# A change to a kernel

A Trainium2 kernel in raw Bass. Each change is traced through the code before it is run; then its result is given, and at the end why.

## The inputs

From the reference program:

~~~python
D_MODEL = 1024
BATCH = 1
SEQ = 1024
DEPTH = 1
CHUNK = 128
A_WIDTH = D_MODEL
A_GROUPS = 8
A_GROUP_DIM = A_WIDTH // A_GROUPS
N_HEADS = 16
HEAD_DIM = 64
B_WIDTH = N_HEADS * HEAD_DIM
DILATED_PATTERNS = ((128, 1), (512, 4), (2048, 16))
BLOCK = 128
N_BRANCHES = 2
EPS = 1e-6
NEG_INF = -1e30
IN_COLS = 3 * A_WIDTH + 4 * B_WIDTH + N_BRANCHES * D_MODEL
DEPTH_2 = 2
N_A = DEPTH_2 // 2
N_B = DEPTH_2 - N_A
EXPAND = 2
D_INNER = EXPAND * D_MODEL
SSM_HEAD_DIM = 64
SSM_HEADS = D_INNER // SSM_HEAD_DIM
N_GROUPS = 4
HEADS_PER_GROUP = SSM_HEADS // N_GROUPS
D_STATE = 128
CONV_K = 4
CONV_DIM = D_INNER + 2 * N_GROUPS * D_STATE
IN_PROJ_DIM = 2 * D_INNER + 2 * N_GROUPS * D_STATE + SSM_HEADS
DT_MIN = 0.001
DT_MAX = 0.1
SB_HEAD_DIM = 64
SB_HEADS = D_MODEL // SB_HEAD_DIM
SB_WIDTH = SB_HEADS * SB_HEAD_DIM
SB_BLOCK = 128
PLE_DIM = 256
NORM_EPS = 1e-6
_drawn_inputs = setup_inputs
def setup_inputs(seed=0):
    out = dict(first_inputs(seed))
    for name, value in second_inputs(seed + 1).items():
        if name != "x":
            out[name + "_2"] = value
    return out
def setup_inputs(seed=0):
    import zlib
    import numpy as np
    out = dict(_drawn_inputs(seed))
    spreads = {}
    factors = {'g_v': 6.271,
     'm_conv_b_2': 5.911,
     'kv_norm_2': 4.08,
     'k_norm_2': 8.0,
     's_norm_2': 4.242,
     'q_norm_2': 8.0,
     'ple_norm_2': 5.928}
    for name, (base, spread) in spreads.items():
        noise = np.random.default_rng([zlib.crc32(name.encode()), seed]).standard_normal(out[name].shape)
        drawn = base * np.exp(spread * noise) if base else spread * noise
        out[name] = __import__('jax').numpy.asarray(drawn.astype(out[name].dtype))
    for name, factor in factors.items():
        out[name] = (out[name] * factor).astype(out[name].dtype)
    return out
~~~

## The kernel

This version passes the check below. Parts that the changes do not touch are left out, as marked.

~~~python
from contextlib import ExitStack
import numpy as np
import concourse.bass as bass
from concourse import mybir
F32 = mybir.dt.float32
F32R = mybir.dt.float32r
ALU = mybir.AluOpType
ACT = mybir.ActivationFunctionType
P = 128
S = 1024
DM = 1024
KT = DM // P
NC = S // P
H = 512
EPS = 1e-6
HEADS = 16
HD = 64
PAIRS = HEADS // 2
NEG = -1e30
GROUPS = 4
GT = 4
# ... lines 22 to 38 left out
class Kernel:
    def __init__(self, nc, ctx, io):
        self.nc, self.io = nc, io
        self.taken = []
        def sb(name, shape, dt=F32):
            return ctx.enter_context(nc.sbuf_tensor(name, shape, dt))
        self.ones = sb("ones", [P, P])
        self.ident = sb("ident", [P, P])
        self.vec = sb("vec", [P, N_VEC])
        self.eps = sb("eps", [P, 1])
# ... lines 49 to 54 left out
        self.whi = sb("whi", [P, 2, 8, P], F32R)
        self.wlo = sb("wlo", [P, 2, 8, P], F32R)
        self.w_land = [ctx.enter_context(nc.semaphore(f"w_land{s}")) for s in range(2)]
        self.w_hi = ctx.enter_context(nc.semaphore("w_hi"))
        self.w_lo = ctx.enter_context(nc.semaphore("w_lo"))
    def semaphores(self, prefix):
        def sem(name):
            self.taken.append(self.nc.alloc_semaphore(prefix + name))
# ... lines 63 to 68 left out
    def gain(self, name, k):
        return self.vec[:, VEC[name] + k:VEC[name] + k + 1]
# ... lines 71 to 76 left out
        n0, count = FIRST[stage], STAGES[stage]
# ... lines 78 to 82 left out
    def split_hi(self, act, lap, s):
        act.wait_ge(self.w_land[s], 16 * lap + 16)
        act.activation(self.whi[:, s, :, :], self.wraw[:, s, :, :], ACT.Copy).then_inc(self.w_hi, 1)
    def split_lo(self, dve, lap, s):
        dve.wait_ge(self.w_hi, 2 * lap + (s + 1))
        dve.tensor_tensor(self.wlo[:, s, :, :], self.wraw[:, s, :, :],
                          self.whi[:, s, :, :].bitcast(F32), ALU.subtract).then_inc(self.w_lo, 1)
    def products(self, pe, out, s, w0, k, xhi, xlo, half, start, stop):
        cols = slice(half * H, half * H + H)
        pe.matmul(out, self.whi[:, s, w0, :], xhi[:, k, cols], start=start, stop=False)
        pe.matmul(out, self.whi[:, s, w0, :], xlo[:, k, cols], start=False, stop=False)
        return pe.matmul(out, self.wlo[:, s, w0, :], xhi[:, k, cols], start=False, stop=stop)
    def dense(self, pe, out, s, xhi, xlo, x_ready=None):
        for k in range(KT):
            if x_ready is not None:
                pe.wait_ge(x_ready, k + 1)
# ... lines 99 to 104 stand in the diff
            act.activation(xhi[:, k, :], src[:, k, :], ACT.Copy).then_inc(done, 1)
        else:
            act.activation(xhi[:, k, :], src[:, k, :], ACT.Copy, scale=self.gain(gain, k)).then_inc(done, 1)
    def tile_lo(self, dve, xlo, xhi, src, k, gain, hi_done, done):
        dve.wait_ge(hi_done, k + 1)
        high = xhi[:, k, :].bitcast(F32)
        if gain is None:
            dve.tensor_tensor(xlo[:, k, :], src[:, k, :], high, ALU.subtract).then_inc(done, 1)
        else:
            dve.scalar_tensor_tensor(xlo[:, k, :], src[:, k, :], self.gain(gain, k), high,
                                     ALU.mult, ALU.subtract).then_inc(done, 1)
# ... lines 116 to 147 left out
    def norm_root(self, act, sums, features, sums_done, root_done):
        act.wait_ge(sums_done, 1)
        act.activation(self.root[:, :], sums[:, 0:NC], ACT.Sqrt, scale=1.0 / features,
                       bias=self.eps[:, 0:1]).then_inc(root_done, 1)
# ... lines 152 to 165 left out
def stage_v(K, block, D, x_sb, xhi, xlo, vN):
    nc, n0 = K.nc, FIRST["v"]
    with ExitStack() as ctx:
        sem = K.semaphores("v_")
        turned = ctx.enter_context(nc.psum_tensor("v_turned", [P, S], F32))
        sums = ctx.enter_context(nc.psum_tensor("v_sums", [P, H], F32))
        scaled = ctx.enter_context(nc.sbuf_tensor("v_scaled", [P, 2, S], F32))
        x_hi, x_lo, sq_done, acc_done = sem("x_hi"), sem("x_lo"), sem("sq"), sem("acc")
        sums_done, root_done, rtok_done = sem("sums"), sem("root"), sem("rtok")
        spread_done, r_done = sem("spread"), sem("r")
        mm, evac, gelu, vsq, vacc = sem("mm"), sem("evac"), sem("gelu"), sem("vsq"), sem("vacc")
# ... lines 177 to 329 left out
def stage_ug(K, block, before, D, xhi, xlo, vN, yhi, ylo):
    nc, io, n0 = K.nc, K.io, FIRST["ug"]
    ends, steps = before
    with ExitStack() as ctx:
# ... lines 334 to 341 left out
        mm, u_scaled, g_scaled, u_gelu, g_silu = sem("mm"), sem("us"), sem("gs"), sem("gelu"), sem("silu")
        ws_land, bs_land, select_go = sem("ws_land"), sem("bs_land"), sem("select_go")
        wm_done, v_scaled, mix, biased, uy, y_done = sem("wm"), sem("vs"), sem("mix"), sem("biased"), sem("uy"), sem("y")
        y_hi, y_lo = sem("y_hi"), sem("y_lo")
# ... lines 346 to 441 left out
    nc, n0 = K.nc, FIRST["pa"]
# ... lines 443 to 445 left out
        mm, g_scaled, g_sig, m_done, spilled = sem("mm"), sem("gs"), sem("sig"), sem("merged"), sem("spilled")
# ... lines 447 to 502 left out
        return dict(mm=mm, g_scaled=g_scaled, spilled=spilled)
# ... lines 504 to 517 left out
def half_done_slot(c, half):
    return SLOT_OF[(2 * c + half) * KT + KT - 1]
def stage_attention(K, block, before, D, xhi, xlo, stack, out, y_first, gates):
    nc, io = K.nc, K.io
    name = "att"
    n0 = FIRST[name]
    TK, TQ, TV, TG = range(4)
    with ExitStack() as ctx:
        sem = K.semaphores(name + "_")
        sb = lambda n, shape: ctx.enter_context(nc.sbuf_tensor(f"{name}_{n}", shape, F32))
# ... lines 528 to 547 left out
        dn, evac = sem("dn"), sem("evac")
# ... lines 549 to 586 left out
        def _(pool):
# ... lines 588 to 606 left out
            def split(p, c):
                K.split_lo(pool, 2 * p + (n0 // 2 + c // 2), c % 2)
# ... lines 609 to 727 left out
        def _(act):
            def split(p, c):
                if not (isinstance(p, int) and p == 0 and c < 2):
                    act.wait_ge(dn, 8 * p + (2 * c - 2))
                K.split_hi(act, 2 * p + (n0 // 2 + c // 2), c % 2)
# ... lines 733 to 768 left out
            def pair(p, q, more):
                for slot in range(19):
# ... lines 771 to 784 left out
                    if more:
                        if slot == half_done_slot(TK, 1) + 1:
# ... lines 787 to 789 left out
                    if slot == half_done_slot(2, 1) + 1:
                        split(p + 2, 0)
                    if more and slot == 18:
                        high_v(p + 1, 1 - q, 0)
                if more:
                    high_v(p + 1, 1 - q, 1)
                part_y(p, 7)
            split(0, 2)
            high(0, 0, TK)
            split(0, 3)
            high(0, 0, TQ)
            split(1, 0)
            for g in range(2):
# ... lines 803 to 808 stand in the diff
                cols = slice(half * H, half * H + H)
                dve.wait_ge(dn, 8 * p + (2 * c + half + 1))
                if c == TK and not (p == 0):
# ... lines 812 to 815 left out
                if c == TQ and p < PAIRS:
# ... lines 817 to 820 left out
            def low_q(p, q, h):
                dve.wait_ge(q_hi, p + 1)
                rows_h = slice(HD * h, HD * h + HD)
                dve.tensor_tensor(stack[HD - HD * h:P - HD * h, q, h, :], qT[rows_h, :],
                                  stack[rows_h, q, h, :].bitcast(F32), ALU.subtract).then_inc(q_lo, 1)
# ... lines 826 to 836 left out
            def normalise(p, r):
                h, i = ROWS[r]
                dve.wait_ge(ex, 16 * p + (r + 1))
                dve.reciprocal(rinv[:, r:r + 1], rsum[:, r:r + 1]).then_inc(ri, 1)
                dve.wait_ge(ri, 16 * p + (r + 1))
                row = rows[:, ROW_AT[r]:ROW_AT[r] + (i + 1) * P]
                dve.tensor_scalar(row, row, rinv[:, r:r + 1], None, ALU.mult).then_inc(even, 1)
            def low_v(p, q, g):
                dve.wait_ge(v_hi, 2 * p + (g + 1))
                v = pV[:, :].rearrange("p (c d) -> p c d", d=P)
                dve.tensor_tensor(v0[:, 4 * g:4 * g + 4, HD:P], v[:, :, 0:HD],
                                  v0[:, 4 * g:4 * g + 4, 0:HD].bitcast(F32), ALU.subtract)
                dve.tensor_tensor(v1[:, q, 4 * g:4 * g + 4, 0:HD], v[:, :, HD:P],
                                  v1[:, q, 4 * g:4 * g + 4, HD:P].bitcast(F32), ALU.subtract).then_inc(v_lo, 1)
            def low_weights(p, u, g):
# ... lines 852 to 854 left out
                dve.tensor_tensor(w_low[:, n % 2, 0:cols], turned[n % 2][:, 0:cols],
                                  w_high[:, n % 2, 0:cols].bitcast(F32), ALU.subtract).then_inc(t_lo, 1)
            def add_y(p, u):
                h, j = u // 4, BLOCKS[u % 4]
                rows_h = slice(HD * h, HD * h + HD)
                dve.wait_ge(y_part, 8 * p + (u + 1))
                if u == 0:
                    dve.wait_ge(y_free, p + 1)
                dve.tensor_tensor(y_sb[rows_h, 2 * P * j:2 * P * j + 2 * P], pO[rows_h, 0:2 * P],
# ... lines 864 to 875 stand in the diff
                        for half in range(2):
                            if half_done_slot(c, half) + 1 == slot:
                                scale(p + 1, 1 - q, c, half)
                    if more:
# ... lines 880 to 882 left out
                    if more and slot == 18:
                        low_v(p + 1, 1 - q, 0)
                scale(p + 1, 1 - q, 3, 1)
                if more:
# ... lines 887 to 896 left out
                    for h in range(2):
                        low_q(0, 0, h)
            for g in range(2):
# ... lines 900 to 905 stand in the diff
    HALF = KT // 2
    with ExitStack() as ctx:
        sem = K.semaphores("pb_")
        D2, D3, D4 = (ctx.enter_context(nc.psum_tensor(f"pb_D{i}", [P, S], F32)) for i in (2, 3, 4))
        late = [t[:, :] for t in (D, D2, D3, D4)]
# ... lines 911 to 913 left out
        y_hi, y_lo, y_land = sem("y_hi"), sem("y_lo"), [sem(f"y_land{k}") for k in range(HALF)]
        mm, g_scaled, g_sig, prod, m_done, a_land = sem("mm"), sem("gs"), sem("sig"), sem("prod"), sem("merged"), sem("a_land")
# ... lines 916 to 933 left out
        def _(pe):
            def gate_tile(i):
                if i == 0:
                    pe.sem_inc(mm, 1)
                else:
                    pe.wait_ge(K.w_lo, 2 * i + (n0 + 1))
                    pe.wait_ge(g_scaled, i)
                    K.dense(pe, D[:, :], 0, xhi, xlo).then_inc(mm, 1)
            def early_tile(i):
# ... lines 943 to 949 stand in the diff
                    pe.wait_ge(g_scaled, HALF)
                if i == HALF + 1:
                    pe.wait_ge(prod, HALF)
                K.dense(pe, late[i - HALF], i % 2, yhi, ylo).then_inc(mm, 1)
# ... lines 954 to 959 left out
        def _(act):
            def early_tile(i):
                act.wait_ge(g_scaled, i + 1)
                act.activation(gate, gate, ACT.Sigmoid).then_inc(g_sig, 1)
                for s in range(2):
                    act.wait_ge(mm, 2 * i + s + 1)
                    K.split_hi(act, i + (n0 // 2 + 1), s)
            def late_tile(i):
                act.wait_ge(g_land[i % 2], 16 * ((i - HALF) // 2) + 16)
                act.activation(loaded_gate[i % 2], loaded_gate[i % 2], ACT.Sigmoid).then_inc(g_sig, 1)
                act.wait_ge(mm, HALF + i + 1)
                K.split_hi(act, n0 // 2 + HALF + (i - HALF) // 2 + 1, i % 2)
                for n in MERGED_PARTS[i]:
# ... lines 973 to 979 stand in the diff
                K.tile_hi(act, yhi, y, k, None, y_hi)
            for i in range(HALF):
# ... lines 982 to 985 left out
        def _(dve):
# ... lines 987 to 992 left out
            def early_tile(i):
# ... lines 994 to 996 left out
                K.split_lo(dve, i + (n0 // 2 + 1), 0)
                dve.wait_ge(mm, 2 * i + 2)
                merge_tile(i, gate, D2[:, :])
                K.split_lo(dve, i + (n0 // 2 + 1), 1)
            def late_tile(i):
                dve.wait_ge(mm, HALF + i + 1)
                merge_tile(i, loaded_gate[i % 2], late[i - HALF])
                K.split_lo(dve, n0 // 2 + HALF + (i - HALF) // 2 + 1, i % 2)
                for n in MERGED_PARTS[i]:
                    dve.wait_ge(o_hi, n + 1)
                    k = (HALF + n) % KT
# ... lines 1008 to 1014 stand in the diff
                early_tile(i)
            for i in range(HALF, KT):
                late_tile(i)
        return dict(mm=mm, prod=prod, o_lo=o_lo)
SH = 32
GH = SH // GROUPS
# ... lines 1021 to 1027 left out
class Decay:
    def __init__(self, nc, ctx, parts):
        sb = lambda n, shape, dt=F32: ctx.enter_context(nc.sbuf_tensor("decay_" + n, shape, dt))
        self.hi, self.lo, self.gain = parts
        self.tri, self.head, self.expA = sb("tri", [P, P]), sb("head", [P, 2, SH]), sb("expA", [P, SH])
def stage_out(K, block, before, f_sb, xhi, xlo, x_dram, decay):
    nc, io, n0, name = K.nc, K.io, FIRST["out"], "out"
    with ExitStack() as ctx:
        sem = K.semaphores(name + "_")
        D = ctx.enter_context(nc.psum_tensor(name + "_D", [P, 2, S], F32))
        raw = ctx.enter_context(nc.sbuf_tensor("decay_raw", [P, KT, SH], F32))
        mm, added = sem("mm"), sem("added")
        order = [(KT // 2 + i) % KT for i in range(KT)]
        sq_done, acc_done, landed, w_done = sem("sq"), sem("acc"), sem("landed"), sem("w_done")
# ... lines 1042 to 1050 left out
        def _(sp):
            sp.wait_ge(before["mm"], 3 * KT // 2)
            sp.dma_start(raw[:, :, :], io["w_dt"][:, :, :]).then_inc(landed, 16)
            sp.dma_start(decay.head[:, :, :], io["dt_head"][:, :].partition_broadcast(P)).then_inc(landed, 16)
            sp.dma_start(decay.tri[:, :], io["causal"][:, :]).then_inc(landed, 16)
# ... lines 1056 to 1068 left out
        def _(pe):
            for n in range(KT):
# ... lines 1071 to 1082 left out
                elif n < KT - 1:
                    K.dense(pe, D[:, n % 2, :], n % 2, xhi, xlo).then_inc(mm, 1)
# ... lines 1085 to 1111 left out
def stage_ssm(K, block, before, xhi, xlo, f_sb, decay, dt, dte, acum, e_acum, e_end, acum_dram):
    nc, io, n0 = K.nc, K.io, FIRST["ssm"]
    out_mm, out_added, out_acc, x_free, add_tile = before
    with ExitStack() as ctx:
        sem = K.semaphores("ssm_")
        sb = lambda n, shape, dt=F32: ctx.enter_context(nc.sbuf_tensor("ssm_" + n, shape, dt))
        D = ctx.enter_context(nc.psum_tensor("ssm_D", [P, S], F32))
# ... lines 1119 to 1131 left out
        yhi = sb("yhi", [P, GT, S], F32R)
# ... lines 1133 to 1141 left out
        ylo = sb("ylo", [P, GT, S], F32R)
# ... lines 1143 to 1149 left out
        dn, evac = sem("dn"), sem("evac")
# ... lines 1151 to 1156 left out
        silu, yz, y_hi, y_lo = sem("silu"), sem("yz"), sem("y_hi"), sem("y_lo")
# ... lines 1158 to 1161 left out
        x_hi, x_lo, dt_mm, copied, stored = sem("x_hi"), sem("x_lo"), sem("dt_mm"), sem("copied"), sem("stored")
# ... lines 1163 to 1357 left out
        def _(act):
            def split(g, m, outs):
                act.wait_ge(dn, OUTS * g + outs)
                K.split_hi(act, 7 * g + (n0 // 2 + m // 2), m % 2)
# ... lines 1362 to 1399 left out
            def group(g):
# ... lines 1401 to 1446 left out
                for k in range(GT - 1):
                    act.wait_ge(yz_early, 3 * g + (k + 1))
                    high_y(k, slice(0, Y_EARLY)).then_inc(y_hi_early, 1)
                for k in range(GT - 1):
                    act.wait_ge(yz, 4 * g + (k + 1))
                    high_y(k, slice(Y_EARLY, S)).then_inc(y_hi, 1)
# ... lines 1453 to 1456 left out
                high_y(GT - 1, slice(0, S)).then_inc(y_hi, 1)
                square_y(2)
                square_y(GT - 1)
# ... lines 1460 to 1466 stand in the diff
            for g in range(GROUPS):
                group(g)
        @block.vector
        def _(dve):
            def split(g, m):
                K.split_lo(dve, 7 * g + (n0 // 2 + m // 2), m % 2)
            def scale(g, o, dst, half):
                cols = slice(half * H, half * H + H)
                dve.wait_ge(dn, OUTS * g + (o + 1))
# ... lines 1476 to 1481 left out
            def start():
                for k in range(KT):
                    if k == KT - 1:
                        add_tile(dve, k)
                    dve.wait_ge(x_hi, k + 1)
                    dve.scalar_tensor_tensor(xlo[:, k, :], f_sb[:, k, :], decay.gain[:, k:k + 1],
                                             xhi[:, k, :].bitcast(F32), ALU.mult, ALU.subtract).then_inc(x_lo, 1)
# ... lines 1489 to 1583 left out
            def group(g):
# ... lines 1585 to 1611 left out
                for slot in range(10):
# ... lines 1613 to 1623 left out
                    if slot == 7:
                        dve.wait_ge(y_turned, 8 * g + 7)
                        for k in range(GT - 1):
                            gate_y(k, slice(0, Y_EARLY)).then_inc(yz_early, 1)
# ... lines 1628 to 1638 left out
                for k in range(GT - 1):
                    dve.wait_ge(y_hi, 4 * g + (k + 1))
                    low_y(k, late).then_inc(y_lo, 1)
# ... lines 1642 to 1644 left out
                gate_y(GT - 1, slice(0, S)).then_inc(yz, 1)
                split(g, 11)
                dve.wait_ge(y_hi, 4 * g + GT)
                low_y(GT - 1, slice(0, S)).then_inc(y_lo, 1)
# ... lines 1649 to 1660 left out
                for j in range(KT):
                    for half in range(2):
                        cols = slice(half * H, half * H + H)
                        dve.wait_ge(dn, OUTS * g + (20 + 2 * j + half + 1))
                        dve.tensor_tensor(tmp[:, cols], banks[2 * j + half], Rg[:, cols],
# ... lines 1666 to 1672 stand in the diff
            for q in (xd, y_done, y_turned):
                dve.sem_inc(q, 1)
            start()
            for g in range(GROUPS):
                group(g)
        @block.gpsimd
        def _(pool):
            def group(g):
                for c in range(STEPS):
# ... lines 1682 to 1686 left out
                    for b in ([0, 1] if c == 0 else [c + 1] if c + 1 < NC else []):
                        pool.wait_ge(row_land[b % 2], 64 * g + (16 * (b // 2) + 16))
                        pool.sem_inc(select_go, 1)
                        pool.affine_select(out=E[b % 2], in_=E[b % 2], compare_op=ALU.is_ge, fill=NEG, base=0,
# ... lines 1691 to 1696 stand in the diff
                q_parts=16, q_square=16, q_sum=17)
def stage_embed(K, block, xhi, xlo, f_sb, unused):
    nc, io, name = K.nc, K.io, "ple0"
    n0 = FIRST[name]
    KP = 2
    with ExitStack() as ctx:
        sem = K.semaphores(name + "_")
        sb = lambda n, shape, dt=F32: ctx.enter_context(nc.sbuf_tensor(f"{name}_{n}", shape, dt))
        D = ctx.enter_context(nc.psum_tensor(name + "_D", [P, 2, S], F32))
        pP = ctx.enter_context(nc.psum_tensor(name + "_pP", [P, 2, S], F32))
        p_raw, p_hi, p_lo = unused[:, 0:KP, :], sb("p_hi", [P, KP, S], F32R), sb("p_lo", [P, KP, S], F32R)
        w_raw = unused[:, KP:2 * KP, :].rearrange("p a (b m) -> p (a b) m", m=P)
        w_raw = w_raw.rearrange("p (j k) m -> p j k m", k=KP)
        w_hi, w_lo = sb("w_hi", [P, KT, KP, P], F32R), sb("w_lo", [P, KT, KP, P], F32R)
# ... lines 1711 to 1713 left out
        landed, parts, p_lows = sem("landed"), sem("parts"), sem("p_lows")
        mm, pm, scaled, sig, gated, added = sem("mm"), sem("pm"), sem("scaled"), sem("sig"), sem("gated"), sem("added")
        x_hi, x_lo, sq_done, acc_done = sem("x_hi"), sem("x_lo"), sem("sq"), sem("acc")
# ... lines 1717 to 1719 left out
        def sigmoid(act, n):
            s = n % 2
            act.wait_ge(scaled, n + 1)
            act.activation(gate[:, s, :], gate[:, s, :], ACT.Sigmoid).then_inc(sig, 1)
# ... lines 1724 to 1746 left out
        def _(sp):
            sp.dma_start(p_raw[:, :, :], io["pT"][0].rearrange("(k p) t -> p k t", p=P)).then_inc(landed, 16)
            sp.dma_start(w_raw[:, :, :, :], io["w_ple"][0].rearrange("j p k m -> p j k m")).then_inc(landed, 16)
            K.load_ahead(sp, name)
        @block.tensor
        def _(pe):
            def embed(j):
                s = j % 2
                if j >= 2:
                    pe.wait_ge(gated, j - 1)
                for k in range(KP):
                    for half in range(2):
                        cols = slice(half * H, half * H + H)
                        pe.matmul(pP[:, s, cols], w_hi[:, j, k, :], p_hi[:, k, cols], start=k == 0, stop=False)
                        pe.matmul(pP[:, s, cols], w_hi[:, j, k, :], p_lo[:, k, cols], start=False, stop=False)
                        last = pe.matmul(pP[:, s, cols], w_lo[:, j, k, :], p_hi[:, k, cols],
                                         start=False, stop=k == KP - 1)
                last.then_inc(pm, 1)
            for j in range(KT):
                s = j % 2
                if j == KT - 1:
                    embed(j)
# ... lines 1769 to 1784 stand in the diff
                    last = K.products(pe, D[:, 1, half * H:half * H + H], 1, k, k, xhi, xlo, half, k == 0, k == KT - 1)
                last.then_inc(x_free if k < KT - 1 else mm, 1)
        @block.scalar
# ... lines 1788 to 1802 stand in the diff
        @block.gpsimd
        def _(pool):
            for n in range(1, KT - 2):
                sum_square(pool, n)
        @block.vector
# ... lines 1808 to 1823 stand in the diff
        steps = dict(sigmoid=sigmoid, square=square, sum_square=sum_square, scale=scale, weigh=weigh)
        return ends, steps
def stage_stick(K, block, before, xhi, xlo, f_sb, f_dram, stack, out, embed):
# ... lines 1827 to 1829 left out
    n0 = FIRST[name]
    TK, TV, TQ, TG = range(4)
    with ExitStack() as ctx:
        sem = K.semaphores(name + "_")
        sb = lambda n, shape: ctx.enter_context(nc.sbuf_tensor(f"{name}_{n}", shape, F32))
        ps = lambda n, cols: ctx.enter_context(nc.psum_tensor(f"{name}_{n}", [P, cols], F32))
        D = ps("D", S)
# ... lines 1837 to 1850 left out
        keep = sb("keep", [P, 2, S + 1])
        rows = sb("rows", [P, ROW_COLS])
        k_root, k_inv = sb("k_root", [P, 16]), sb("k_inv", [P, 16])
# ... lines 1854 to 1859 stand in the diff
        kRaw, square, kN = K.sq[:, 0, :], K.sq[:, 1, :], K.sq[:, 1, :]
        dn, evac = sem("dn"), sem("evac")
        v_turn, v_hi, v_lo = sem("v_turn"), sem("v_hi"), sem("v_lo")
# ... lines 1863 to 1866 left out
        landed, masks, w_gain, recip = sem("landed"), sem("masks"), sem("w_gain"), sem("recip")
        turn, t_hi, t_lo, pv = sem("turn"), sem("t_hi"), sem("t_lo"), sem("pv")
        y_part, y_add, y_out, silu, gated = sem("y_part"), sem("y_add"), sem("y_out"), sem("silu"), sem("gated")
        x_hi, x_lo, sums_done, root_done = sem("x_hi"), sem("x_lo"), sem("sums"), sem("root")
# ... lines 1871 to 1881 left out
        def _(sp):
            sp.wait_ge(ends["added"], KT)
            sp.dma_start(select[:, :], io["select"][:, :]).then_inc(landed, 16)
# ... lines 1885 to 1895 left out
            sp.wait_ge(qk, 16 * (PAIRS - 1))
# ... lines 1897 to 1903 left out
            for j in range(KT):
                sp.wait_ge(e_copy, 2 * j + 2)
                sp.dma_start(embed[j, :, :], K.sq[:, j % 2, :]).then_inc(e_left[j % 2], 16)
                if j == KT - 3:
                    sp.wait_ge(qk, 16 * PAIRS)
# ... lines 1909 to 1913 left out
        def output_parts(act, k):
            if k < KT - 1:
                act.wait_ge(y_land[k], 16)
            else:
                act.wait_ge(y_out, PAIRS)
            if k == KT // 2:
                act.wait_ge(e_mm, 2 * KT)
            src = f_sb[:, k, :] if k < KT - 1 else y_sb[:, :]
            act.activation(xhi[:, k, :], src, ACT.Copy).then_inc(o_hi, 1)
        def output_low_parts(dve, k):
            src = f_sb[:, k, :] if k < KT - 1 else y_sb[:, :]
            dve.wait_ge(o_hi, k + 1)
            dve.tensor_tensor(xlo[:, k, :], src, xhi[:, k, :].bitcast(F32), ALU.subtract).then_inc(o_lo, 1)
        @block.tensor
        def _(pe):
# ... lines 1929 to 1955 left out
            def head_sums(p, which):
                pe.wait_ge(squared, 2 * p + (which + 1))
                if which == 1:
                    pe.wait_ge(v_lo, 2 * p + 2)
                elif not (p == 0):
                    pe.wait_ge(rooted, 2 * p)
                for c in range(NC):
                    last = pe.matmul(pV[:, 2 * c:2 * c + 2], square[:, c * P:c * P + P], select[:, :],
                                     start=True, stop=True)
                last.then_inc(summed, 1)
# ... lines 1966 to 2023 left out
            def embed_half(n):
                j, half = n // 2, n % 2
                if n == 0:
                    pe.wait_ge(e_low, 2)
                    pe.wait_ge(evac, 8 * PAIRS + 2)
# ... lines 2029 to 2037 left out
            def pair(p, q, more):
                u = 0
                for slot in range(19):
                    if slot < 16:
                        score(p, q, slot)
                    if not more:
                        for n in EMBED_HALVES.get(slot, ()):
                            embed_half(n)
                    if more:
                        units(p + 1, u, u + UNITS[slot])
# ... lines 2048 to 2056 stand in the diff
            pe.wait_ge(ends["scaled"], KT - 1)
            pe.wait_ge(K.w_lo, n0 + 1)
            for half in range(2):
# ... lines 2060 to 2072 left out
            pe.wait_ge(masks, 4)
# ... lines 2074 to 2077 left out
        def _(act):
            def split(p, c):
                if not (isinstance(p, int) and p == 0 and c < 2):
                    act.wait_ge(dn, 8 * p + (2 * c - 2))
                if not (isinstance(p, int) and p == PAIRS):
                    act.wait_ge(w_gain, 4 * p + (c + 1))
                K.split_hi(act, 2 * p + (n0 // 2 + c // 2), c % 2)
# ... lines 2085 to 2098 left out
            def root_of(p, which):
                act.wait_ge(summed, 2 * p + (which + 1))
                act.activation((q_root if which else k_root)[:, :], pV[:, 0:16], ACT.Sqrt, scale=1.0 / HD,
                               bias=K.eps[:, 0:1]).then_inc(rooted, 1)
# ... lines 2103 to 2120 left out
            AUX = dict(k_parts=lambda p, q: high(p, q, TK), q_parts=lambda p, q: high(p, q, TQ),
                       k_square=lambda p, q: square_of(p, q, 0), q_square=lambda p, q: square_of(p, q, 1),
                       k_sum=lambda p, q: root_of(p, 0), q_sum=lambda p, q: root_of(p, 1),
# ... lines 2124 to 2126 left out
            def gate(p, q):
                act.wait_ge(evac, 8 * p + 10)
                act.wait_ge(v_turn, 2 * p + 2)
                act.activation(K.acc[:, :], gT[:, q, :], ACT.Sigmoid).then_inc(silu, 1)
# ... lines 2131 to 2172 left out
            def pair(p, q, more):
                for slot in range(19):
# ... lines 2175 to 2180 left out
                    if slot == 1:
                        gate(p, q)
                        split(p + 1, 1)
                    if not more:
                        if slot in (2, 3):
                            act.wait_ge(e_land, 32)
                            act.wait_ge(dn, 8 * PAIRS)
# ... lines 2188 to 2200 stand in the diff
                        output_parts(act, k)
            act.sem_inc(sig, 1)
            act.wait_ge(ends["mm"], KT - 1)
            split(0, 0)
            for k in range(KT - 1):
                act.wait_ge(ends["x_free"], k + 1)
                K.tile_hi(act, xhi, f_sb, k, None, x_hi)
            steps["sigmoid"](act, KT - 1)
            act.wait_ge(ends["mm"], KT)
            split(0, 1)
            steps["square"](act, KT - 1)
            K.tile_hi(act, xhi, f_sb, KT - 1, None, x_hi)
            K.norm_root(act, pV, DM, sums_done, root_done)
            act.wait_ge(masks, 4)
# ... lines 2215 to 2220 left out
        def _(dve):
            def split(p, c):
                K.split_lo(dve, 2 * p + (n0 // 2 + c // 2), c % 2)
            def scale(p, q, c, half):
                cols = slice(half * H, half * H + H)
                dve.wait_ge(dn, 8 * p + (2 * c + half + 1))
# ... lines 2227 to 2233 left out
            def products(p, r):
# ... lines 2235 to 2238 left out
                dve.tensor_tensor_scan(k, k, first[:, S - n:S][:, ::-1], 0.0, ALU.mult, ALU.max).then_inc(scan, 1)
            def low_v(p, q, g):
# ... lines 2241 to 2244 left out
                dve.tensor_tensor(v1[:, q, 4 * g:4 * g + 4, 0:HD], v[:, :, HD:P],
                                  v1[:, q, 4 * g:4 * g + 4, HD:P].bitcast(F32), ALU.subtract).then_inc(v_lo, 1)
            def low_weights(p, u, g):
# ... lines 2248 to 2250 left out
                dve.tensor_tensor(w_low[:, n % 2, 0:cols], turned[n % 2][:, 0:cols],
                                  w_high[:, n % 2, 0:cols].bitcast(F32), ALU.subtract).then_inc(t_lo, 1)
# ... lines 2253 to 2264 left out
            def norm_k(p, g):
                dve.wait_ge(k_spread, 2 * p + (g + 1))
                k = kRaw[:, g * H:g * H + H]
                dve.scalar_tensor_tensor(k, k, gains[:, 0:1], pV[:, :], ALU.mult, ALU.mult).then_inc(k_done, 1)
# ... lines 2269 to 2274 left out
            def low_q(p, q, h):
                dve.wait_ge(q_hi, p + 1)
                rows_h = slice(HD * h, HD * h + HD)
                dve.tensor_tensor(stack[HD - HD * h:P - HD * h, q, h, :], qT[rows_h, :],
                                  stack[rows_h, q, h, :].bitcast(F32), ALU.subtract).then_inc(q_lo, 1)
# ... lines 2280 to 2293 left out
            def ahead(p, q, slot):
# ... lines 2295 to 2302 left out
                if slot == half_done_slot(1, 1) + 1:
                    split(p, 3)
                aux(p, q, slot)
            def pair(p, q, more):
                for slot in range(19):
# ... lines 2308 to 2313 left out
                    if not more and slot == 2:
                        split(p + 1, 1)
                    if not more and slot in (3, 4):
                        dve.wait_ge(e_high, slot - 2)
                        dve.tensor_tensor(e_lo[slot - 3], e_raw[slot - 3], e_hi[slot - 3].bitcast(F32),
# ... lines 2319 to 2329 stand in the diff
                        output_low_parts(dve, k)
            dve.sem_inc(evac, 2)
            dve.sem_inc(t_lo, 2)
            dve.sem_inc(y_add, 1)
            split(0, 0)
            for k in range(KT - 2):
                K.tile_lo(dve, xlo, xhi, f_sb, k, None, x_hi, x_lo)
            steps["scale"](dve, KT - 1)
            K.tile_lo(dve, xlo, xhi, f_sb, KT - 2, None, x_hi, x_lo)
            steps["weigh"](dve, KT - 1)
            split(0, 1)
            steps["sum_square"](dve, KT - 1)
# ... lines 2342 to 2354 stand in the diff
        @block.gpsimd
        def _(pool):
            def gain(p, c):
                n = (p + (n0 // 4)) * 2 + c // 2
                pool.wait_ge(K.w_land[c % 2], 16 * n + 16)
                g = K.vec[:, VEC["kv_norm"]:VEC["kv_norm"] + KT] if c in (TK, TV) else \
                    K.vec[:, VEC["s_norm"]:VEC["s_norm"] + KT]
                tile = K.wraw[:, c % 2, :, :]
                pool.tensor_tensor(tile, tile, g.unsqueeze(2).to_broadcast([P, KT, P]), ALU.mult).then_inc(w_gain, 1)
            def weigh(p, r):
# ... lines 2365 to 2369 left out
                pool.tensor_tensor(row, row,
                                   keep[:, r % 2, S - n + 1:S + 1], ALU.mult).then_inc(ex, 1)
# ... lines 2372 to 2377 left out
            def low_k(p, q):
# ... lines 2379 to 2381 left out
                for h in range(2):
                    rows_h = slice(HD * h, HD * h + HD)
                    pool.tensor_tensor(k_low[rows_h, h, :], kT[rows_h, :],
                                       stack[rows_h, q, 2 + h, :].bitcast(F32), ALU.subtract).then_inc(k_lo, 1)
# ... lines 2386 to 2423 left out
            pool.wait_ge(masks, 4)
# ... lines 2425 to 2450 left out
    nc, n0 = K.nc, FIRST["sout"]
    with ExitStack() as ctx:
        sem = K.semaphores("sout_")
        D = ctx.enter_context(nc.psum_tensor("sout_D", [P, 2, S], F32))
        mm, added, sq_done, acc_done, x_free = sem("mm"), sem("added"), sem("sq"), sem("acc"), sem("x_free")
# ... lines 2456 to 2515 left out
def stage_last(K, block, before, xhi, xlo, h, product, embed, out):
    nc, io, name = K.nc, K.io, "ple1"
    n0 = FIRST[name]
    ends, steps = before
    with ExitStack() as ctx:
        sem = K.semaphores(name + "_")
        D = ctx.enter_context(nc.psum_tensor(name + "_D", [P, 2, S], F32))
        spread = ctx.enter_context(nc.psum_tensor(name + "_spread", [P, S], F32))
        sums = ctx.enter_context(nc.psum_tensor(name + "_sums", [P, H], F32))
        gate = K.sq
        mm, scaled, sig, gated, added = sem("mm"), sem("scaled"), sem("sig"), sem("gated"), sem("added")
        x_hi, x_lo, sums_done, root_done = sem("x_hi"), sem("x_lo"), sem("sums"), sem("root")
# ... lines 2528 to 2601 left out
def bass_program(nc, io, out):
    with ExitStack() as ctx:
        K = Kernel(nc, ctx, io)
        def tensors(stack, *names, dt=F32):
            return [stack.enter_context(nc.sbuf_tensor(n, [P, KT, S], dt)) for n in names]
# ... lines 2607 to 2609 left out
        embed = nc.dram_tensor("embed", (KT, P, S), F32, kind="Internal").ap()
# ... lines 2611 to 2614 left out
        with ExitStack() as b1:
# ... lines 2616 to 2618 left out
            with ExitStack() as b2:
# ... lines 2620 to 2622 left out
                with nc.Block() as block:
                    with nc.psum_tensor("a_D", [P, 2, S], F32) as D:
# ... lines 2625 to 2627 left out
                        with ExitStack() as b3:
                            yhi, ylo = tensors(b3, "ya_hi", "ya_lo", dt=F32R)
# ... lines 2630 to 2634 left out
                with nc.Block() as block, ExitStack() as b3:
                    with bank, ExitStack() as b4:
                        yhi, ylo = tensors(b4, "yb_hi", "yb_lo", dt=F32R)
                        before = stage_pb(K, block, D, xhi, xlo, y_dram, y, yhi, ylo, branch_a, gates, y)
                    with ExitStack() as shared:
                        parts = [shared.enter_context(nc.sbuf_tensor("decay_" + n, [P, KT, SH], F32R)) for n in ("hi", "lo")]
                        parts.append(shared.enter_context(nc.sbuf_tensor("decay_gain", [P, KT], F32)))
# ... lines 2642 to 2648 left out
                with nc.Block() as block:
                    with nc.sbuf_tensor("ple_in", [P, 4, S], F32) as unused:
# ... lines 2651 to 2693 left out
    put("q_g", np.tile(a["q_norm_2"][0], 2))
    put("k_g", np.tile(a["k_norm_2"], 2))
# ... lines 2696 to 2714 left out
~~~

## The check

Each version is built for the chip and then run in the instruction-level simulator with its race detector on. The run must end, and the outputs must be finite and agree with the reference within bounds. A version can fail by a data race, a semaphore race, a deadlock, NaN or inf, wrong values, a read of memory that it has not written, or a refusal by the build. The simulator fills memory that was never written with NaN and refuses most reads of bytes that still belong to an earlier tile. The race detector takes semaphore waits and drains, with what follows from them, as order. Queue order serves between TensorE's matmuls and transposes, except in the row-tile case below; on another engine it does not order a compute instruction's write after an earlier compute instruction's read, whatever the distance. It also counts as data races, when nothing orders them, two engines on one PSUM bank and 32-partition quadrant, reads included; two matmuls from different row tiles of one tiling mode into one bank and quadrant; and two Pool instructions in which different Q7 cores both read or both write the same 16 partitions, the cores being counted from each operand's start partition. A wait on an engine's compute instruction covers its earlier compute instructions. Most reads of SBUF or PSUM bytes last written under another tensor's name are refused, padding included.

## Change 1, to the kernel above

~~~diff
--- before.py
+++ after.py
@@ -99,6 +99,18 @@
             for half in range(2):
                 last = self.products(pe, out[:, half * H:half * H + H], s, k, k, xhi, xlo, half,
                                      k == 0, k == KT - 1)
+        return last
+    def dense_by_parts(self, pe, out, s, xhi, xlo, hi_ready, lo_ready):
+        for k in range(KT):
+            pe.wait_ge(hi_ready, k + 1)
+            for half in range(2):
+                cols = slice(half * H, half * H + H)
+                pe.matmul(out[:, cols], self.whi[:, s, k, :], xhi[:, k, cols], start=k == 0, stop=False)
+                pe.matmul(out[:, cols], self.wlo[:, s, k, :], xhi[:, k, cols], start=False, stop=False)
+            pe.wait_ge(lo_ready, k + 1)
+            for half in range(2):
+                cols = slice(half * H, half * H + H)
+                last = pe.matmul(out[:, cols], self.whi[:, s, k, :], xlo[:, k, cols], start=False, stop=k == KT - 1)
         return last
     def tile_hi(self, act, xhi, src, k, gain, done):
         if gain is None:
@@ -803,6 +815,7 @@
                 high_v(0, 0, g)
             for p in range(PAIRS):
                 pair(p, p % 2, p < PAIRS - 1)
+            split(PAIRS + 1, 1)
         @block.vector
         def _(dve):
             def scale(p, q, c, half):
@@ -864,12 +877,14 @@
                                   part[rows_h, :], ALU.add).then_inc(y_add, 1)
             def pair(p, q, more):
                 for slot in range(19):
-                    if 1 <= slot <= 16:
+                    if 1 <= slot < 16:
                         normalise(p, slot - 1)
                     if slot in range(5, 19, 2):
                         add_y(p, slot // 2 - 2)
                     for unit, g in turns_of(slot - 1):
                         low_weights(p, unit, g)
+                    if slot == 16:
+                        normalise(p, 15)
                     if slot < 16:
                         add_bias(p, slot)
                     for c in range(4):
@@ -900,6 +915,7 @@
                 low_v(0, 0, g)
             for p in range(PAIRS):
                 pair(p, p % 2, p < PAIRS - 1)
+            K.split_lo(dve, 2 * (PAIRS + 1) + n0 // 2, 1)
 MERGED_PARTS = {4: (0, 1, 2), 5: (3, 4), 6: (5,), 7: (6, 7)}
 def stage_pb(K, block, D, xhi, xlo, y_dram, y, yhi, ylo, spill, gates, merged):
     nc, n0 = K.nc, FIRST["pb"] + 4
@@ -943,7 +959,10 @@
                 pe.wait_ge(K.w_lo, 2 * i + (n0 + 2))
                 if i >= 1:
                     pe.wait_ge(prod, i)
-                K.dense(pe, D2[:, :], 1, yhi, ylo, y_lo if i == 0 else None).then_inc(mm, 1)
+                if i == 0:
+                    K.dense_by_parts(pe, D2[:, :], 1, yhi, ylo, y_hi, y_lo).then_inc(mm, 1)
+                else:
+                    K.dense(pe, D2[:, :], 1, yhi, ylo).then_inc(mm, 1)
             def late_tile(i):
                 pe.wait_ge(K.w_lo, n0 + HALF + i + 1)
                 if i == HALF:
@@ -973,7 +992,6 @@
                     act.wait_ge(m_done, n + 2)
                     k = (HALF + n) % KT
                     act.activation(xhi[:, k, :], merged[:, k, :], ACT.Copy).then_inc(o_hi, 1)
-            K.split_hi(act, n0 // 2, 1)
             for k in range(KT):
                 if k >= HALF:
                     act.wait_ge(y_land[k - HALF], 16)
@@ -1008,7 +1026,6 @@
                     dve.tensor_tensor(xlo[:, k, :], merged[:, k, :], xhi[:, k, :].bitcast(F32),
                                       ALU.subtract).then_inc(o_lo, 1)
             dve.sem_inc(m_done, 1)
-            K.split_lo(dve, n0 // 2, 1)
             for k in range(KT):
                 K.tile_lo(dve, ylo, yhi, y, k, None, y_hi, y_lo)
             for i in range(HALF):
@@ -1460,7 +1477,7 @@
                 act.wait_ge(sums_done, g + 1)
                 act.activation(K.root[:, :], pCB[:, 0:NC], ACT.Sqrt, scale=1.0 / GC,
                                bias=K.eps[:, 0:1]).then_inc(root_done, 1)
-                for m in range(4):
+                for m in range(4 if g < GROUPS - 1 else 3):
                     split(g, 12 + m, 24 + 4 * m)
             act.sem_inc(cb_copy, 1)
             start()
@@ -1666,7 +1683,7 @@
                                           ALU.mult).then_inc(evac, 1)
                         dve.wait_ge(evac, OUTS * g + (20 + 2 * j + half + 3))
                         dve.tensor_tensor(f_sb[:, j, cols], f_sb[:, j, cols], tmp[:, cols], ALU.add).then_inc(scaled, 1)
-                    if j % 2 == 1:
+                    if j % 2 == 1 and not (g == GROUPS - 1 and j == KT - 1):
                         split(g, 12 + j // 2)
                     dve.wait_ge(scaled, 16 * g + (2 * j + 2))
             dve.sem_inc(evac, 2)
@@ -1691,6 +1708,7 @@
                                            pattern=[[0, GH], [1, P]], channel_multiplier=-1).then_inc(sel, 1)
             for g in range(GROUPS):
                 group(g)
+PARTS_SLOT = 11
 EMBED_HALVES = {4: (0,), 5: (1,), 6: (2,), 7: (3,), 8: (4,), 9: (5,), 10: (6,), 11: (7,), 12: (8,), 13: (9,),
             14: (10,), 15: (11,), 16: (12,), 17: (13,), 18: (14, 15)}
 AUX_SLOT = dict(k_square=5, k_sum=6, k_wide=8, k_spread0=9, k_spread1=10, v_turn0=12, v_turn1=13, k_parts=11, k_low=17,
@@ -1769,16 +1787,18 @@
                 pe.wait_ge(K.w_lo, n0 + j + 1)
                 if j >= 2:
                     pe.wait_ge(scaled, j - 1)
-                if j < KT - 1:
-                    K.dense(pe, D[:, s, :], s, xhi, xlo, x_lo if j == 0 else None).then_inc(mm, 1)
                 if j == 0:
-                    pe.wait_ge(p_lows, 2)
+                    K.dense_by_parts(pe, D[:, s, :], s, xhi, xlo, x_hi, x_lo).then_inc(mm, 1)
+                elif j < KT - 1:
+                    K.dense(pe, D[:, s, :], s, xhi, xlo).then_inc(mm, 1)
                 if j == 1:
                     pe.wait_ge(acc_done, KT)
                     K.norm_sums(pe, sums, sums_done)
+                    pe.wait_ge(p_lows, 2)
+                    embed(0)
                     K.norm_spread(pe, spread, rtok_done, 1, spread_done)
                     pe.wait_ge(r_done, 1)
-                if j < KT - 1:
+                if 0 < j < KT - 1:
                     embed(j)
             for k in range(KT):
                 for half in range(2):
@@ -1788,15 +1808,18 @@
         def _(act):
             for k in range(KT):
                 K.tile_hi(act, xhi, f_sb, k, name, x_hi)
+            K.split_hi(act, n0 // 2, 1)
             act.wait_ge(landed, 32)
             act.activation(p_hi[:, :, :], p_raw[:, :, :], ACT.Copy).then_inc(parts, 1)
             act.activation(w_hi[:, :, :, :], w_raw[:, :, :, :], ACT.Copy).then_inc(parts, 1)
             for k in range(KT):
                 K.square(act, f_sb[:, k, :], k, sq_done, acc_done)
+            act.wait_ge(mm, 1)
+            K.split_hi(act, n0 // 2 + 1, 0)
             K.norm_root(act, sums, DM, sums_done, root_done)
             for n in range(KT - 1):
                 sigmoid(act, n)
-                if n < KT - 2:
+                if 0 < n < KT - 2:
                     act.wait_ge(mm, n + 1)
                     K.split_hi(act, n // 2 + (n0 // 2 + 1), n % 2)
                 square(act, n)
@@ -1808,16 +1831,19 @@
         def _(dve):
             for k in range(KT):
                 K.tile_lo(dve, xlo, xhi, f_sb, k, name, x_hi, x_lo)
+            K.split_lo(dve, n0 // 2, 1)
+            dve.wait_ge(parts, 1)
+            dve.tensor_tensor(p_lo[:, :, :], p_raw[:, :, :], p_hi[:, :, :].bitcast(F32), ALU.subtract).then_inc(p_lows, 1)
             dve.wait_ge(parts, 2)
-            dve.tensor_tensor(p_lo[:, :, :], p_raw[:, :, :], p_hi[:, :, :].bitcast(F32), ALU.subtract).then_inc(p_lows, 1)
             dve.tensor_tensor(w_lo[:, :, :, :], w_raw[:, :, :, :], w_hi[:, :, :, :].bitcast(F32),
                               ALU.subtract).then_inc(p_lows, 1)
             K.sum_squares(dve, KT, sq_done, acc_done)
+            K.split_lo(dve, n0 // 2 + 1, 0)
             K.norm_recip(dve, root_done, rtok_done)
             K.norm_copy(dve, spread, spread_done, r_done)
             for n in range(KT - 1):
                 scale(dve, n)
-                if n < KT - 2:
+                if 0 < n < KT - 2:
                     K.split_lo(dve, n // 2 + (n0 // 2 + 1), n % 2)
                 weigh(dve, n)
         ends = dict(mm=mm, pm=pm, scaled=scaled, gated=gated, added=added, acc=new_acc, x_free=x_free)
@@ -1854,6 +1880,7 @@
         q_root, q_inv = sb("q_root", [P, 16]), sb("q_inv", [P, 16])
         q_pos, q_neg = sb("q_pos", [P, 2, 16]), sb("q_neg", [P, 2, 16])
         gains = sb("gains", [P, 1])
+        spare = sb("spare", [P, PAIRS])
         select = sb("select", [P, 2])
         first = sb("first", [P, S])
         kT = K.sq[:, 0, :]
@@ -2048,9 +2075,11 @@
                         u += UNITS[slot]
                     for unit, g in turns_of(slot - 1):
                         values(p, q, unit, g)
+                    if more and slot == AUX_SLOT["k_sum"]:
+                        head_sums(p + 1, 0)
                     for unit, g in turns_of(slot):
                         turn_weights(p, unit, g)
-                    if more:
+                    if more and slot != AUX_SLOT["k_sum"]:
                         aux(p + 1, slot)
             pe.sem_inc(pv, 2)
             pe.sem_inc(turn, 4)
@@ -2188,13 +2217,15 @@
                             act.activation(e_hi[slot - 2], e_raw[slot - 2], ACT.Copy).then_inc(e_high, 1)
                         for n in EMBED_HALVES.get(slot - 1, ()):
                             embed_copy(n)
+                        if PARTS_SLOT <= slot < PARTS_SLOT + KT // 2:
+                            output_parts(act, slot - PARTS_SLOT)
                     if more:
                         ahead(p + 1, 1 - q, slot)
-                if not more:
+                if more:
+                    act.activation(spare[:, p:p + 1], K.eps[:, 0:1], ACT.Sigmoid)
+                else:
                     for n in EMBED_HALVES[18]:
                         embed_copy(n)
-                    for k in range(KT // 2):
-                        output_parts(act, k)
                 part_y(p, 7)
                 if not more:
                     for k in range(KT // 2, KT):
@@ -2319,11 +2350,10 @@
                                           ALU.subtract).then_inc(e_low, 1)
                     if more:
                         ahead(p + 1, 1 - q, slot)
+                    elif PARTS_SLOT < slot <= PARTS_SLOT + KT // 2:
+                        output_low_parts(dve, slot - PARTS_SLOT - 1)
                 if more:
                     scale(p + 1, 1 - q, 3, 1)
-                else:
-                    for k in range(KT // 2):
-                        output_low_parts(dve, k)
                 add_y(p, 7)
                 if not more:
                     for k in range(KT // 2, KT):
@@ -2342,13 +2372,14 @@
             K.tile_lo(dve, xlo, xhi, f_sb, KT - 1, None, x_hi, x_lo)
             K.norm_recip(dve, root_done, rtok_done)
             K.norm_copy(dve, scores, spread_done, r_done)
-            dve.wait_ge(landed, 16)
-            dve.memset(first[:, 0:S - P], 0.0).then_inc(masks, 1)
-            dve.tensor_copy(first[:, S - P:S], K.ident[:, :]).then_inc(masks, 1)
-            dve.memset(keep[:, :, S:S + 1], 0.0).then_inc(masks, 1)
-            dve.tensor_tensor(gains[:, :], K.gain("q_g", 0), K.gain("k_g", 0), ALU.mult).then_inc(masks, 1)
             for slot in range(19):
                 ahead(0, 0, slot)
+                if slot == half_done_slot(0, 0) + 1:
+                    dve.wait_ge(landed, 16)
+                    dve.memset(first[:, 0:S - P], 0.0).then_inc(masks, 1)
+                    dve.tensor_copy(first[:, S - P:S], K.ident[:, :]).then_inc(masks, 1)
+                    dve.memset(keep[:, :, S:S + 1], 0.0).then_inc(masks, 1)
+                    dve.tensor_tensor(gains[:, :], K.gain("q_g", 0), K.gain("k_g", 0), ALU.mult).then_inc(masks, 1)
             scale(0, 0, 3, 1)
             for p in range(PAIRS):
                 pair(p, p % 2, p < PAIRS - 1)
~~~

### Trace

1. Hunks in order.
- `dense_by_parts`: new helper; reads `whi`, `wlo`, xhi, xlo; waits `hi_ready`, `lo_ready`.
- Attention act/dve tails: `split(PAIRS + 1, 1)` and `K.split_lo(dve, 2 * (PAIRS + 1) + n0 // 2, 1)`; `w_hi`, `w_lo`, slot 1.
- Attention dve pair: `normalise(p, 15)` moves behind `low_weights` in slot 16.
- `stage_pb`: first early tile by parts into `D2`; both slot-1 splits removed.
- `stage_ssm`: last group skips m=15 on act and dve.
- `PARTS_SLOT = 11`.
- `stage_embed`: first tile by parts; `embed(0)` moves into j=1; tile n0+1 split is added; tile n0+2 split is hoisted; `p_lo` waits `parts` 1.
- `stage_stick`: `spare` [P, 8]; `head_sums(p + 1, 0)` ahead of `turn_weights`; four output parts move to slots 11..14 (act) and 12..15 (dve); dummy Sigmoid; mask setup enters the `ahead` loop.

2. `dense_by_parts`. For k=0, each half gets `start=True` on its first matmul, then whi·xhi, wlo·xhi, and later whi·xlo. Do the open groups clear each other? A half is H=512 fp32, one 2 KiB bank. The PSUM page of the Trainium skill limits the clear to the bank written, so halves stay apart. The last matmul is whi·xlo at k=7 with `stop`; the returned `last` is the final one issued, and matmuls complete in order. The three products per k are the same set as in `products`. xhi[k] is covered by `hi_ready` k+1 and xlo[k] by `lo_ready` k+1. Both callers wait on `K.w_lo` first, which follows `w_hi`. Closed.

3. Attention tail, tile numbers. Act: lap = 18 + n0//2, slot 1, tile att+37. It waits `dn` >= 8*9 + 2*1 - 2 = 72. Does `dn` reach 72? In the last pair `scale(p + 1, 1 - q, 3, 1)` is unconditional and waits 8*8 + 7 + 1 = 72, so an existing wait already needs it. The DVE tail uses the same lap and slot. The removed lines used `(FIRST["pb"] + 4)//2`, slot 1. The existing `split(p + 2, 0)` at p=7 is tile att+36, slot 0, the partner of that removed tile, so 32 attention tiles plus 4 give the same number. `whi[1]` and `wlo[1]` were last read by tile 35, covered by `dn` 72 and, on DVE, by `w_hi`.

4. Has tile att+37 landed inside this stage? `split_hi` waits `w_land[1]`. The issue of that load (lines 549 to 586) is left out. The passing code must load tile att+36 here, and ssm shows both first tiles of the following stage split in the stage before. Nothing printed shows the load missing.

5. Who else increments `w_lo` here? `K.split_lo(pool, ...)`: Pool does the attention tiles, while DVE now does tile 37. Could DVE's increment arrive before Pool's for tile 36, and meet a wait for att+37? DVE goes last, after `add_y(7, 7)` waits `y_part` 64, and after `w_hi` for tile 37. Those waits order tile 35's low part by way of `dn` 72; tile 36's order depends on Pool and PE lines that are left out. pb's `early_tile(0)` waits n0+2 and so needs both increments. `gate_tile(0)` is only a `sem_inc` in pb, which suggests that tile 36 is multiplied inside attention, with its wait unseen. This remains the open risk; no printed line makes it a race.

6. `normalise(p, 15)` after `low_weights` of `turns_of(15)`: can those turns need row 15? `add_y` for u=6 stands at slot 17 and u=7 after slot 18; units advance every two slots with rows 2u and 2u+1. By that spacing slot 15 turns unit 6, rows 12 and 13, normalised by slot 14. Row 15 is for unit 7. `turns_of` itself is left out, but the spacing agrees with no cycle.

7. pb after removal. `early_tile(0)` waits `w_lo` >= n0+2, now supplied earlier. `split_hi` for n0//2+1 slot 0 still waits `mm` 1. Counts are unchanged.

8. ssm. Act now does m=12,13,14; DVE does j=1,3,5, giving 12,13,14. Tile 57 moves to embed as `n0 // 2`, slot 1, on both engines. Embed act order is tile n0+1, then n0+2 (lap n0//2+1, slot 0), then n=1 gives lap n0//2+1, slot 1. DVE follows the same order. No tile is skipped or repeated. Overwriting slot 0 is guarded by `act.wait_ge(mm, 1)`, and DVE follows through `w_hi`.

9. Embed deadlock walk. PE j=0 needs x_hi 8 and x_lo 8, both before the new waits. Act then reaches `mm` 1. PE j=1 needs `w_lo` n0+2, which DVE gives before `sum_squares`. Then `acc_done`, sums, `p_lows` 2, `embed(0)`; act's root waits only `sums_done`. No cycle.
`p_lo` with `parts` 1: the first increment is `p_hi`, and act waited `landed` 32. Good.
PSUM: `D` takes 4 banks and `pP` 4, so sums and spread must be views. Does `embed(0)` between sums and spread hit them? It writes `pP[:, 0]`. The old order ran `embed(0)` before sums and spread with no evacuation wait between, and held only `embed(1)` behind `r_done`, so they lie in `pP[:, 1]` or `D`, not in slot 0. Closed by that order.

10. Stick, `head_sums`. `AUX_SLOT` has only `k_sum` at 6, so skipping `aux` there drops nothing else. Its wait `squared` comes from act's slot 5, a slot earlier. No new cycle.

11. Output parts. Act at slots 11..14 writes xhi[:, 0..3]. Who reads those? Inside `pair`, `units` runs only under `more`, and act waited `dn` 8*PAIRS in slots 2 and 3. Does the embedding operand live there? The explicit `if k == KT // 2: act.wait_ge(e_mm, 2 * KT)` guards tiles 4..7 only; four tiles of S hold the two [P, 2S] operands. DVE slots 12..15 give k=0..3 after `o_hi` k+1, so xlo follows the same chain. `y_land[k]` must be raised before slot 11: if those loads stood behind `e_copy` 12 there would be a cycle, since act copies half 11 only at slot 16. They are not printed; the wait for `qk` 16*(PAIRS-1) precedes an unseen group of lines that can hold them. Order on act and DVE over k is kept at 0..7.

12. `spare` is written one column per pair but the last from `K.eps`, never read; 32 bytes of payload. It is legal on ScalarE, and the columns are disjoint.

13. Masks. Act, PE and Pool wait `masks` 4. DVE now first needs `scale(0, 0, 0, 0)`, `dn` 1. Is `dn` 1 behind PE's `masks` wait? PE waits `K.w_lo` n0+1 and enters `for half in range(2)` before `pe.wait_ge(masks, 4)`; that is tile 0's product. Act's `split(0, 0)` and `split(0, 1)` also precede its masks wait. DVE's `split(0, 2)` would need act after masks, but tile 0's second half finishes in a later slot than its first. `norm_k` reads `gains` only after `k_spread`, which descends from act's masks wait. `keep` is read by Pool after masks.

14. Weighing. No printed line gives a certain fault. The riskiest access is DVE's new `w_lo` increment beside Pool's in attention; its data side closes by `act.wait_ge(dn, 72)`, while its count order is unseen. Next come the unseen issue points of the tile 37 and `y_land` loads. The forecast is a pass, with a semaphore race as the main alternative.

Verdict before the run: it passes the check (chance of passing: 68 in 100).

### Result

The version failed with a semaphore race.

~~~text
SemaphoreRace: DVE (I-9126) increments semaphore 103:w_lo from 77 to 78 and is not ordered after PE (I-6153)'s wait for it >= 77, which can be met by Pool (I-1876) (incremented it to 77) and also by this update: on hardware the wait may pass after either.
~~~

## Trying a fix

Step 5 names this risk: with attention's n0 at 40, Pool's 77 is tile 76, DVE's 78 is tile 77, and PE waits for 77. The new DVE tail set it off. Order after Pool's increment would cure it; a wait on `K.w_lo` there keeps the early split.

~~~diff
--- before.py
+++ after.py
@@ -916,4 +916,5 @@
             for p in range(PAIRS):
                 pair(p, p % 2, p < PAIRS - 1)
+            dve.wait_ge(K.w_lo, 4 * (PAIRS + 1) + n0 + 1)
             K.split_lo(dve, 2 * (PAIRS + 1) + n0 // 2, 1)
 MERGED_PARTS = {4: (0, 1, 2), 5: (3, 4), 6: (5,), 7: (6, 7)}
~~~

The wait is for 36 + 40 + 1 = 77, so DVE's step to 78 follows Pool's increments that PE's wait counts. DVE itself makes the next step, so its own wait is safe. Pool's increment to 77 needs the high part that act splits earlier, and likely nothing behind this DVE tail, so no cycle is expected. Faults later in the run, around the moved output parts or mask setup, may still have been hidden. Chance of passing: 75 in 100.

The patched version passed the check.

The run confirms that ordering DVE after Pool's increment clears the report; the patched version was not run on a chip. The patch cures the fault with one of the two orders that would each do. The Pool and PE lines concerned are left out; the message names their increment and wait, and the run shows that the new wait causes no deadlock. It keeps the early split and gives up only DVE's freedom to finish it before Pool's last one. Pool could make the split itself instead, but its tail is not printed. The run tested the change's other hunks together, so none is proven alone.

## Why change 1 failed

The deciding rule is the message's, with its other half: an increment that a wait did not count is safe when it is ordered after the wait, or after the increments that the wait counted. It races only when it is ordered after neither, as here.

On a chip, harm needs DVE's increment before Pool's: the count would reach 77 with `wlo` slot 0 unfinished. If Pool is always first, only the checker objects. No printed line of the failing version orders the two, so this stays unclear (not run).

In the passing kernel the same split stood in `stage_pb`, after DVE's attention work; likely the hand-over between those stages protected it.

The trace in hindsight. Step 5 reached the right place and let it go. It asked whether DVE's increment could "meet a wait for att+37", then wrote "no printed line makes it a race". The test had to be inverted: a pass needs a line that places DVE after PE's wait for 77 or after Pool's increment to 77. The printed waits on `dn` stop at 72, one tile short, and no printed wait on DVE reaches Pool's last increment.

That PE's wait lies in attention could be inferred. `gate_tile(0)` in `stage_pb` does only `pe.sem_inc(mm, 1)`, while the other gate tiles wait `2 * i + (n0 + 1)`, which at i=0 would be 77. Step 5 noticed the `sem_inc` too.

It also leaned on `add_y(7, 7)` and `y_part` 64, which order attention's output and say nothing about Pool's increment for tile att+36. Step 14 repeated `act.wait_ge(dn, 72)` as closing the data side, true only for slot 1, and treated the count order as merely unseen.

To carry over. When a semaphore increment moves earlier, or to another engine beside a second incrementer, find each wait on that semaphore which the increment could now help to meet. Unless the wait counts that increment too, require that it be ordered, directly or through other waits, after that wait or after the increments which it counts. A count ending one tile earlier, as `dn` 72 does here, is not enough.
